# A change to a kernel

A Trainium2 kernel in raw Bass. Each change is traced through the code before it is run; then its result is given, and at the end why.

## The inputs

From the reference program:

~~~python
D_MODEL = 1024
BATCH = 1
SEQ = 512
DEPTH = 1
N_MIXERS = 3
NORM_EPS = 1e-6
RW_HEAD = 64
RW_HEADS = D_MODEL // RW_HEAD
RW_WIDTH = RW_HEADS * RW_HEAD
RW_DECAY_RANK = 64
RW_AAA_RANK = 64
RW_VRES_RANK = 32
RW_GN_EPS = 64e-5
SSD_EXPAND = 2
SSD_WIDTH = SSD_EXPAND * D_MODEL
SSD_HEAD = 64
SSD_HEADS = SSD_WIDTH // SSD_HEAD
SSD_GROUPS = 8
SSD_STATE = 128
SSD_CONV = 4
SSD_CHUNK = 128
SSD_CONV_DIM = SSD_WIDTH + 2 * SSD_GROUPS * SSD_STATE
SB_HEAD = 64
SB_HEADS = D_MODEL // SB_HEAD
SB_WIDTH = SB_HEADS * SB_HEAD
SB_BLOCK = 128
SB_SCALE = 1.0 / math.sqrt(SB_HEAD)
CTX_LEN = 256
GRID_W = 64
F_WIDTH = D_MODEL // 2
F_GROUPS = 4
F_GROUP_DIM = F_WIDTH // F_GROUPS
HEAD_DIM = 64
NA_WIDTH = D_MODEL - F_WIDTH
NA_HEADS = NA_WIDTH // HEAD_DIM
MIX_WIDTH = F_WIDTH + NA_WIDTH
IN_COLS = 2 * F_WIDTH + 4 * NA_WIDTH
WIN_ROWS_MAX = 8
WIN_COLS = 16
EPS = 1e-6
NEG_INF = -1e30
_drawn_inputs = setup_inputs
def setup_inputs(seed=0):
    out = dict(first_inputs(seed))
    for name, value in second_inputs(seed + 1).items():
        if name != "x":
            out[name + "_2"] = value
    return out
def setup_inputs(seed=0):
    import zlib
    import numpy as np
    out = dict(_drawn_inputs(seed))
    spreads = {}
    factors = {'l0_w_up': 5.234,
     'l0_k_k': 3.035,
     'l0_gn_b': 8.0,
     'norm_g_2': 7.303,
     'b_ada_2': 3.648,
     'q_norm_g_2': 8.0,
     'k_norm_g_2': 8.0,
     'rel_bias_2': 46.808}
    for name, (base, spread) in spreads.items():
        noise = np.random.default_rng([zlib.crc32(name.encode()), seed]).standard_normal(out[name].shape)
        drawn = base * np.exp(spread * noise) if base else spread * noise
        out[name] = __import__('jax').numpy.asarray(drawn.astype(out[name].dtype))
    for name, factor in factors.items():
        out[name] = (out[name] * factor).astype(out[name].dtype)
    return out
~~~

## The kernel

This version passes the check below. Parts that the changes do not touch are left out, as marked.

~~~python
import math
from contextlib import ExitStack
import numpy as np
import concourse.bass as bass
from concourse import mybir
T, D, P = 512, 1024, 128
KT, NT = D // P, T // P
PAIRS, HEADS, HD = 8, 16, 64
BLK = 16
LEVELS = 2
CH, NE = 64, T // 64
BATCHES, UNITS = 4, 16
# ... lines 13 to 16 left out
CTX, NAH, GW, GH = 256, 8, 64, 8
# ... lines 18 to 75 left out
def rwkv_then_grid_block(nc, x, vecs, consts, dft_t, near, w_in, w_up, a_up, w_out,
# ... lines 77 to 81 left out
    with stack:
# ... lines 83 to 288 left out
        qk_squared, qk_done = sem("qk_squared"), sem("qk_done")
# ... lines 290 to 343 left out
        ITEMS = [("ck", c) for c in range(4)] + [("kk", c) for c in range(4)] + [("q", c) for c in range(4)]
        V_TILES = (1, 2, 3, 5, 6, 0)
        PU = NT * NAH // 2
        BESIDE = [("g2", c) for c in (4, 5, 6, 7, 0, 1, 2, 3)] + [("f", c) for c in range(4)]
        A_PAIR = len(BESIDE) * 3 * KT // PU
        def begins(i):
            return i * 3 * KT // A_PAIR
        def ends(i):
            return ((i + 1) * 3 * KT - 1) // A_PAIR
        def beside_at(p, pair_of):
            return [i for i in range(len(BESIDE)) if pair_of(i) == p]
# ... lines 355 to 360 left out
        def _(pe):
# ... lines 362 to 694 left out
                    for t in range(2):
                        c = 2 * h + i
                        last = nc.tensor.transpose(o[:, i * 256 + t * P:i * 256 + (t + 1) * P],
                                                   CX[:, t, c * P:(c + 1) * P], ident)
                last.then_inc(bank_full[where["cT", h][0]], 1)
            items = []
            def head_norm(i):
                n = CTX if ITEMS[i][0] == "ck" else T
                pe.wait_ge(qk_squared, i + 1)
                o = next_bank(("ss", i))
                mm(o[:, 0:n], heads1, DTMP[i % 2][:, 0:n], start=True, stop=True)\
                    .then_inc(bank_full[where["ss", i][0]], 1)
            def xn_output(name, c):
                lo, hi = split_weights()
                o = next_bank((name, c))
                for k in range(KT):
                    if (name, c) == ("kk", 0):
                        pe.wait_ge(xn_split, k + 1)
                    last = split_product(o, lo, hi, XNLO[k][:, :], XNHI[k][:, :], k)
                full(last, (name, c))
            def qk_output(name, c, w, h):
                if name == "ck":
                    o = next_bank((name, c))
                    full(accumulate(o[:, 0:CTX], lambda k: w[:, k, h * P:(h + 1) * P], lambda k: CNT[:, k, :]),
                         (name, c))
                else:
                    xn_output(name, c)
                items.append((name, c))
                if len(items) > 1:
                    head_norm(len(items) - 2)
            project_y(1, 1)
            project_y(2, 1)
            turn_x1(0)
            project_y(3, 1)
            block_key[taken[0] - 1] = ("o", 3, 1)
            turn_x1(1)
            for h in range(4):
                stored(pe, ("cT", h))
            for nb in range(2):
                w = weights()
                for h in range(2):
                    qk_output("ck", 2 * nb + h, w, h)
                    if nb != h:
                        turn_x1(2 + nb)
            for t in range(NT):
                stored(pe, ("xT", t, 0))
                stored(pe, ("xT", t, 1))
            pe.wait_ge(pads_ready, 1)
            for nb in range(2):
                w = weights()
                for b3 in range(3):
                    o = next_bank(("vv", nb, b3))
                    for i, t in enumerate(V_TILES[2 * b3:2 * b3 + 2]):
                        oi = o[:, i * 256:(i + 1) * 256]
                        if t:
                            last = accumulate(oi, (lambda k: XNP[:, k, t * P:(t + 1) * P]) if t < 5 else
                                              (lambda k: CNT[:, k, (t - 5) * P:(t - 4) * P]), lambda k: w[:, k, :])
                            continue
                        for k in range(KT):
                            for h, at in ((0, 4 * P), (1, HD)):
                                last = mm(oi[side[h], :], XNP[:, k, at:at + HD], w[:, k, :], start=(k == 0),
                                          stop=(k == KT - 1), skip_group_check=True)
                    full(last, ("vv", nb, b3))
            for name in ("kk", "q"):
                for c in range(4):
                    qk_output(name, c, None, None)
            head_norm(len(items) - 1)
            def beside(p):
                for m in range(p * A_PAIR, (p + 1) * A_PAIR):
                    i, r = divmod(m, 3 * KT)
                    k, s = divmod(r, 3)
                    key = BESIDE[i]
                    if r == 0:
                        split_weights()
                        out_bank(key, 5 + i % 2)
                    slot = (taken[0] - 1) % 3
                    w, v = ((WHI, XNHI), (WHI, XNLO), (WLO, XNHI))[s]
                    last = mm(banks[5 + i % 2][:, :], w[slot][:, k * P:(k + 1) * P], v[k][:, :], start=(r == 0),
                              stop=(r == 3 * KT - 1))
                    if r == 3 * KT - 1:
# ... lines 775 to 780 stand in the diff
                for i in range(2):
                    mm(o[i][:, 0:WIN], q[i], KTP[rows[i], c, qt * P:qt * P + WIN], start=True, stop=True,
                       skip_group_check=True)
                for i in range(2):
                    mm(o[i][:, WIN:WIN + CTX], q[i], CK[rows[i], c, :], start=True, stop=True, skip_group_check=True)\
                        .then_inc(bank_full[where["s", 2 * p + i][0]], 1)
            def turn_probs(n):
                stored(pe, ("s", n))
                o = out_bank(("pt", n), 2 + n % 2)
                for i in range(4):
                    last = nc.tensor.transpose(o[:, i * P:(i + 1) * P], PB[n % 4][:, i * P:(i + 1) * P], ident)
                last.then_inc(bank_full[2 + n % 2], 1)
            def take_values(p):
                qt, c = divmod(p, NAH // 2)
                stored(pe, ("pt", 2 * p))
                stored(pe, ("pt", 2 * p + 1))
                b = 4 if qt % 2 == 0 else 7
                o = out_bank(("at", qt), b) if c == 0 else banks[b]
                for i in range(4):
                    t = qt + i if i < 2 else 3 + i
                    for h in range(2):
                        last = mm(o[HD * h:HD * h + HD, c * P:(c + 1) * P], VP[:, t, (2 * c + h) * HD:(2 * c + h + 1) * HD],
                                  PT[(2 * p + h) % 4][:, i * P:(i + 1) * P], start=(i == 0), stop=(i == 3),
                                  skip_group_check=True)
                last.then_inc(bank_full[b], 1) if c == NAH // 2 - 1 else last.then_inc(pv_done, 1)
            def turn_sums(qt):
                pe.wait_ge(sums_spread, qt + 1)
                o = out_bank(("rsum", qt), 2)
# ... lines 809 to 815 stand in the diff
            for p in range(PU + 2):
                if p < PU:
                    scores(p)
                if 1 <= p < PU + 1:
                    turn_probs(2 * p - 2)
                    turn_probs(2 * p - 1)
                if p >= 2:
                    take_values(p - 2)
                if p < PU:
                    beside(p)
                if p >= 5 and p % 4 == 1:
                    turn_sums(p // 4 - 1)
            cos128, sin128 = con("dft128")[:, 0:P], con("dft128")[:, P:2 * P]
            pe.wait_ge(folded, 4)
            for t in range(2):
                for i, (u, wave) in enumerate(((UE, cos128), (UO, sin128))):
                    o = next_bank(("uc", i, t))
                    for g in range(4):
                        last = mm(o[:, g * P:(g + 1) * P], u[:, g, t * P:(t + 1) * P], wave, start=True, stop=True)
                    last.then_inc(bank_full[where["uc", i, t][0]], 1)
            o = next_bank("uc256")
            for g in range(4):
                last = mm(o[0:1, g * P:(g + 1) * P], U256[:, g:g + 1], cos128, start=True, stop=True)
            last.then_inc(bank_full[where["uc256"][0]], 1)
            dft = weights()
            half = T // 2 + 1
            for g in range(4):
                o = next_bank(("yf", g))
                at = slice(g * P, (g + 1) * P)
                for t in range(2):
                    stored(pe, ("uc", 0, t))
                    mm(o[:, 0:half], UC[:, 0, t, at], dft[:, t, 0:half], start=(t == 0), stop=False)
                stored(pe, "uc256")
                mm(o[:, 0:half], UCS[:, at], dft[0:1, 2, 0:half], start=False, stop=True)
                for t in range(2):
                    stored(pe, ("uc", 1, t))
                    last = mm(o[:, half:T], UC[:, 1, t, at], dft[:, t, half:T], start=(t == 0), stop=(t == 1))
                full(last, ("yf", g))
            w = weights()
            for n in range(4):
                o = next_bank(("fo", n))
                for k in range(4):
                    stored(pe, ("yf", k))
                full(accumulate(o[:, :], lambda k: w[:, k, n * P:(n + 1) * P], lambda k: YF[:, k, :], 4), ("fo", n))
            for h in range(2):
                pe.wait_ge(gdiag_ready, h + 1)
                o = next_bank(("gx", h))
                full_ins = mm(o[:, :], con("ones"), GDIAG[h], start=True, stop=True)
                full_ins.then_inc(bank_full[where["gx", h][0]], 1)
            for nb in range(4):
                weights()
                slot = (taken[0] - 1) % 3
                for th in range(2):
                    o = next_bank(("z", nb, th))
                    if nb == 0 and th == 0:
                        pe.wait_ge(mx_split, 4)
                    if th == 0:
                        pe.wait_ge(w2_split, nb + 1)
                    for i in range(2):
                        at = slice((2 * th + i) * P, (2 * th + i + 1) * P)
                        for k in (4, 5, 6, 7, 0, 1, 2, 3):
                            if (nb, th, i) == (0, 0, 0) and k < 4:
                                pe.wait_ge(mx_split_d, k + 1)
                            wk = slice(k * 256, (k + 1) * 256)
                            oi = o[:, i * 256:(i + 1) * 256]
                            mm(oi, MXHI[k][:, at], W2HI[nb][:, wk], start=(k == 4), stop=False)
                            mm(oi, MXHI[k][:, at], W2LO[slot][:, wk], start=False, stop=False)
                            last = mm(oi, MXLO[k][:, at], W2HI[nb][:, wk], start=False, stop=(k == 3))
                    full(last, ("z", nb, th))
        @block.sync
        def _(sp):
            x_t = x.rearrange("(t p) n -> p t n", p=P)
            for t in range(NT):
                sp.dma_start(V[:, t, :], x_t[:, t, :]).then_inc(x_here[t], 16)
            for n, (src, k, w) in enumerate(stream):
                if n >= 3:
                    key = block_key[n - 3]
                    if isinstance(key, int):
                        sp.wait_ge(mods_block, key)
                    else:
# ... lines 896 to 919 left out
        def _(act):
# ... lines 921 to 1140 left out
            def root(i):
                n = CTX if ITEMS[i][0] == "ck" else T
                o = arrived(act, ("ss", i))
                if i >= 2:
                    act.wait_ge(qk_done, i - 1)
                q = ITEMS[i][0] == "q"
# ... lines 1147 to 1165 left out
            for i, key in enumerate(ITEMS):
# ... lines 1167 to 1182 left out
            root(len(ITEMS) - 1)
            def take_beside(i):
                name, c = BESIDE[i]
# ... lines 1186 to 1192 left out
            for p in range(PU + 1):
                for i in beside_at(p - 1, ends):
# ... lines 1195 to 1203 left out
                for i in beside_at(p + 2, begins):
# ... lines 1205 to 1230 left out
        def _(dve):
# ... lines 1232 to 1446 left out
            def head_dst(i):
                name, c = ITEMS[i]
                return {"q": QT[:, c, :], "kk": KTP[:, c, HD:HD + T], "ck": CK[:, c, :]}[name]
            def scale_heads(i):
                n = CTX if ITEMS[i][0] == "ck" else T
                stored(dve, ("ss", i))
                r = DROOT[i % 2][:, 0:n]
                own.own(nc.vector.reciprocal(r, r))
                stored(dve, ITEMS[i])
                TT(head_dst(i), head_dst(i), r, MUL).then_inc(qk_done, 1)
            def split_w(i):
                n = SPLIT_D[i]
                dve.wait_ge(weights_rounded, len(SPLIT_A) + i + 1)
                TT(WLO[n % 3][:, :], WR[n % 3][:, 0:1024], WHI[n % 3][:, :].bitcast(f32), SUB)\
                    .then_inc(weights_split_d, 1)
            for i, key in enumerate(ITEMS):
                n = CTX if key[0] == "ck" else T
                if i == 4:
                    for c in range(KT):
                        dve.wait_ge(xn_rounded, c + 1)
                        TT(XNLO[c][:, :], XNP[:, c, HD:HD + T], XNHI[c][:, :].bitcast(f32), SUB).then_inc(xn_split, 1)
                    split_w(0)
                    split_w(1)
                if i >= 4:
                    split_w(i - 4 + 2)
                dve.wait_ge(qk_squared, i + 1)
                g = VECS[:, VEC["q_gain"]:VEC["q_gain"] + 1] if key[0] == "q" else \
                    VECS[:, VEC["k_gain"]:VEC["k_gain"] + 1]
                free(TS(head_dst(i), arrived(dve, key)[:, 0:n], g, None, MUL), key)
                if i:
                    scale_heads(i - 1)
            scale_heads(len(ITEMS) - 1)
            def gate_beside(i):
                c = BESIDE[i][1]
                dve.wait_ge(gate2_tanh, i + 1)
                free(STT(GATE[:, c, :], GATE[:, c, :], 1.0, arrived(dve, ("g2", c))[:, :], ADD, MUL), ("g2", c))
            def fold(i):
                c = BESIDE[i][1]
                stored(dve, ("f", c))
                o = FIN
                for at, first, last in ((0, GH, GH + 251), (252, 1, 3)):
                    n = last - first + 1
                    mirror = T + GH - 1 - last if at == 0 else GH - last
                    a, b = o[:, first:first + n], turned_round(o[:, mirror:mirror + n])
                    TT(UE[:, c, at:at + n], a, b, ADD)
                    TT(UO[:, c, at:at + n], a, b, SUB)
                nc.vector.tensor_copy(UE[:, c, 255:256], o[:, 0:1])
                nc.vector.tensor_copy(U256[:, c:c + 1], o[:, 4:5]).then_inc(folded, 1)
            def spread_waves(g):
                dve.wait_ge(sines_out, g + 1)
                o = arrived(dve, ("yf", g))
                a, b = o[:, 1:T // 2], SINES[:, g, 1:T // 2]
                TT(YF[:, g, 1:T // 2], a, b, ADD)
                TT(turned_round(YF[:, g, T // 2 + 1:T]), a, b, SUB)
                free(nc.vector.tensor_copy(YF[:, g, 0:T // 2 + 1:T // 2], o[:, 0:T // 2 + 1:T // 2]), ("yf", g))
            def mask_scores(n):
                qt, h = divmod(n, NAH)
                o = arrived(dve, ("s", n))
                if n >= 4:
                    arrived(dve, ("pt", n - 4))
                if n >= 4:
                    stored(dve, ("s", n - 4))
                m = MXN[:, 2 * (n % 4):2 * (n % 4) + 1]
                m2 = MXN[:, 2 * (n % 4) + 1:2 * (n % 4) + 2]
                own.own(nc.vector.tensor_reduce(m, o[:, WIN:512], AX.X, MAX))
                own.own(nc.vector.tensor_tensor_reduce(
                    out=PB[n % 4][:, 0:WIN], in0=o[:, 0:WIN], in1=BM[:, (0, 1, 1, 2)[qt], h, :], scale=1.0, scalar=m,
                    op0=ADD, op1=MAX, accum_out=m2))
                TS(MXN2[:, n % 4:n % 4 + 1], m2, -1.0, None, MUL).then_inc(masked, 1)
            def copy_turned_probs(n):
                o = arrived(dve, ("pt", n))
                if n >= 4:
                    qt, c = divmod((n - 4) // 2, NAH // 2)
                    if c == NAH // 2 - 1:
                        arrived(dve, ("at", qt))
                    else:
                        dve.wait_ge(pv_done, qt * (NAH // 2 - 1) + c + 1)
                free(nc.vector.tensor_copy(PT[n % 4], o[:, :]), ("pt", n))
            def invert_sums(qt):
                stored(dve, ("s", NAH * qt + NAH - 1))
# ... lines 1527 to 1538 stand in the diff
                dst = MIX[:, 4:8, :].rearrange("p c (r col) -> p c col r", r=GH)[:, :, 16 * qt:16 * qt + 16, :]
                for i in range(4):
                    ins = STT(dst[:, i], o[:, i], 0.5, g[:, i], MUL, MUL)
# ... lines 1542 to 1555 stand in the diff
                    gate_out(p // 4 - 1)
                if 1 <= p < PU + 1:
                    copy_turned_probs(2 * p - 2)
                    copy_turned_probs(2 * p - 1)
                for i in beside_at(p + 1, begins):
                    if i >= 2:
                        split_w(8 + i)
            for g in range(4):
                spread_waves(g)
            for h in range(2):
                TT(GDIAG[h].rearrange("p (c n) -> p c n", c=4), ident.unsqueeze(1).broadcast_to([P, 4, P]),
                   MODS[:, 16 + 4 * h:20 + 4 * h, 0:1].broadcast_to([P, 4, P]), MUL).then_inc(gdiag_ready, 1)
            def split_mx(c):
                dve.wait_ge(mx_rounded, 4 + c + 1)
                TT(MXLO[c][:, :], MIX[:, c, :], MXHI[c][:, :].bitcast(f32), SUB).then_inc(mx_split_d, 1)
            for n in range(4):
                stored(dve, ("g2", n))
                o = arrived(dve, ("fo", n)).rearrange("p (r col) -> p r col", r=GH)
                free(STT(MIX[:, n, :].rearrange("p (r col) -> p r col", r=GH), o, 0.5,
                         GATE[:, n, :].rearrange("p (col r) -> p r col", r=GH), MUL, MUL), ("fo", n))
                if n:
                    split_mx(n - 1)
            split_mx(3)
            for h in range(2):
                free(nc.vector.tensor_copy(GX[:, 512 * h:512 * h + 512], arrived(dve, ("gx", h))[:, :]), ("gx", h))
            for i in range(8):
                nb, th = divmod(i, 2)
                if i == 0:
                    stored(dve, ("gx", 0))
                    stored(dve, ("gx", 1))
                o = arrived(dve, ("z", nb, th)).rearrange("p (j n) -> p j n", j=2)
                if i >= 4:
                    dve.wait_ge(out_stored[i % 4], 16)
                free(TT(OUTB[i % 4], o, GX[:, nb * 256:(nb + 1) * 256].unsqueeze(1).broadcast_to([P, 2, 256]), MUL),
                     ("z", nb, th))
        @block.gpsimd
        def _(pool):
            TT, TS = nc.gpsimd.tensor_tensor, nc.gpsimd.tensor_scalar
            own = Steps(pool, pool_steps)
            def split_w(i):
                n = SPLIT_A[i]
                pool.wait_ge(weights_rounded, i + 1)
                TT(WLO[n % 3][:, :], WR[n % 3][:, 0:1024], WHI[n % 3][:, :].bitcast(f32), SUB)\
                    .then_inc(weights_split, 1)
            for i in range(2 * KT):
                split_w(i)
            pool.wait_ge(vectors_ready, 1)
            for c in range(KT):
                pool.wait_ge(a_ready, c + 1)
                TS(KMOD, AB[:, c, :], vec("k_a", c), NKA[:, c:c + 1], MUL, ADD).then_inc(kmod_ready, 1)
                pool.wait_ge(kmod_ready, c + 1)
                stored(pool, ("k", c))
                own.own(TT(KB[:, c, :], KB[:, c, :], KMOD, MUL))
                stored(pool, ("r", c))
                if c:
                    pool.wait_ge(bonus_done, c)
                TT(RKT, KB[:, c, :], AR[:, 1, c, :], MUL).then_inc(rk_ready, 1)
                pool.wait_ge(decays_ready, c + 1)
                pool.wait_ge(rk_ready, c + 1)
                TT(KB[:, c, :], KB[:, c, :], E2, MUL).then_inc(kappa_ready, 1)
                if c >= 6:
                    split_w(2 * KT + c - 6)
            for c in range(2, KT):
                split_w(2 * KT + c)
            pool.wait_ge(kappa_ready, KT)
            TT(CST[:, 3:4], CST[:, 6:7], CST[:, 6:7], ADD).then_inc(pool_phase, 1)
            others_done(pool, 1, pool_phase)
            arrived(pool, "bonus")
            nc.gpsimd.memset(YL, 0.0).then_inc(y_zeroed, 1)
            blocks = con("blocks").rearrange("p (m n) -> p m n", n=BLK).unsqueeze(1)
            def expand(g):
                e, hb = ORDER[g]
                if e == 0:
                    pool.wait_ge(inv_back[hb], 128)
                if g >= 3:
                    pool.wait_ge(sa_ready, g - 2)
                x = XST[:, hb, :, :, e, :].rearrange("p s c n -> p (s c) n")
                TT(XS[:, g % 3].rearrange("p s c (m n) -> p (s c) m n", n=BLK),
                   x.unsqueeze(2).broadcast_to([P, 8, CH // BLK, BLK]),
                   blocks.broadcast_to([P, 8, CH // BLK, BLK]), MUL).then_inc(expanded, 1)
# ... lines 1636 to 1680 left out
            def spread_sums(qt):
                pool.wait_ge(sums_inverted, qt + 1)
                if qt:
                    arrived(pool, ("rsum", qt - 1))
                s = SUMS[:, 8 + 8 * qt:16 + 8 * qt].unsqueeze(2).broadcast_to([P, NAH, HD])
                nc.gpsimd.tensor_copy(RSUM.rearrange("p (h n) -> p h n", h=NAH), s).then_inc(sums_spread, 1)
            for qt in range(NT):
                spread_sums(qt)
# ... lines 1689 to 1739 left out
~~~

## The check

Each version is built for the chip and then run in the instruction-level simulator with its race detector on. The run must end, and the outputs must be finite and agree with the reference within bounds. A version can fail by a data race, a semaphore race, a deadlock, NaN or inf, wrong values, a read of memory that it has not written, or a refusal by the build. The simulator fills memory that was never written with NaN and refuses most reads of bytes that still belong to an earlier tile.

## Change 1, to the kernel above

~~~diff
--- before.py
+++ after.py
@@ -775,6 +775,8 @@
                         full(last, key)
             def scores(p):
                 qt, c = divmod(p, NAH // 2)
+                if qt == 0:
+                    pe.wait_ge(qk_done, 8 + c + 1)
                 o = [out_bank(("s", 2 * p + i), i) for i in range(2)]
                 rows = [slice(HD * i, HD * i + HD) for i in range(2)]
                 q = [QT[rows[i], c, qt * P:(qt + 1) * P] for i in range(2)]
@@ -809,7 +811,6 @@
                 for c in range(4):
                     last = nc.tensor.transpose(o[:, c * P:(c + 1) * P], RSUM[:, c * P:(c + 1) * P], ident)
                 last.then_inc(bank_full[2], 1)
-            pe.wait_ge(qk_done, len(ITEMS))
             for nb in range(2):
                 for b3 in range(3):
                     stored(pe, ("vv", nb, b3))
@@ -1527,12 +1528,13 @@
                 s1, s2 = SUMS[:, 8 + 8 * qt:16 + 8 * qt], SUMS[:, 40 + 8 * qt:48 + 8 * qt]
                 own.own(TT(s1, s1, s2, ADD))
                 nc.vector.reciprocal(s1, s1).then_inc(sums_inverted, 1)
-            def gate_out(qt):
+            def gate_sums(qt):
                 for c in range(4, 8):
                     stored(dve, ("g2", c))
                 r = arrived(dve, ("rsum", qt)).rearrange("p (c n) -> p c n", c=4)
                 ins = TT(RGATE, GATE[:, 4:8, qt * P:(qt + 1) * P], r, MUL)
                 free(ins, ("rsum", qt))
+            def gate_out(qt):
                 stored(dve, ("rsum", qt))
                 o = arrived(dve, ("at", qt)).rearrange("p (c col r) -> p c col r", c=4, r=GH)
                 g = RGATE.rearrange("p c (col r) -> p c col r", r=GH)
@@ -1542,14 +1544,20 @@
                     if i < 3:
                         own.did(ins)
                 free(ins, ("at", qt))
+            def took_beside(p):
+                for i in beside_at(p - 1, ends):
+                    gate_beside(i) if BESIDE[i][0] == "g2" else fold(i)
             own.did(nc.vector.memset(UO[:, :, 255:256], 0.0))
             dve.wait_ge(bm_ready, 1)
             for p in range(PU + 3):
+                if p >= 6 and p % 4 == 2:
+                    took_beside(p)
+                    gate_sums(p // 4 - 1)
                 if p < PU:
                     mask_scores(2 * p)
                     mask_scores(2 * p + 1)
-                for i in beside_at(p - 1, ends):
-                    gate_beside(i) if BESIDE[i][0] == "g2" else fold(i)
+                if p < 6 or p % 4 != 2:
+                    took_beside(p)
                 if p >= 4 and p % 4 == 0:
                     invert_sums(p // 4 - 1)
                 if p >= 6 and p % 4 == 2:
~~~

### Trace

1. Hunks in order.
- `scores` gains `pe.wait_ge(qk_done, 8 + c + 1)` when `qt == 0`. Operands are QT, KTP, CK; output banks 0 and 1.
- The PE's single `pe.wait_ge(qk_done, len(ITEMS))` (12) before the `vv` waits goes.
- On DVE, `gate_out` splits: `gate_sums` reads bank 2 (`rsum`), writes RGATE and frees; `gate_out` keeps the `at` part.
- `took_beside(p)` wraps the gate/fold loop. At p = 6, 10, 14, 18 it and `gate_sums` run before `mask_scores`.

2. Does the new wait cover every operand? ITEMS holds ck at 0..3, kk at 4..7, q at 8..11. `scale_heads(i)` ends with `.then_inc(qk_done, 1)`, in order of i, on DVE alone. The Trainium skill's PSUM page calls the VectorE queue strict FIFO and says engine-attached increments fire on completion. Value 9+c therefore means q c is scaled, and kk c (value 5+c) and ck c (value 1+c) with it. `divmod(p, 4)` gives p=0: 9, p=1: 10, p=2: 11, p=3: 12. From p=4 on the PE has passed 12. The KTP pads are covered by the earlier `pe.wait_ge(pads_ready, 1)`.

3. What else did the removed wait order? VP keeps its `stored(pe, ("vv", nb, b3))` loop. Banks 0 and 1 go through `out_bank`, and bank 5 in `beside(0)` too; its body is left out, but keys such as `ss` and `q` are released through `stored`/`free`. Matmuls write only PSUM, so early SBUF damage would need another engine to run ahead. DVE itself reaches `mask_scores` only after `scale_heads(11)`. ACT takes item 0 at its p=2, since `ends(0)` = 23//18 = 1, behind the p=0 and p=1 score work that consumes `masked`. The printed lines show no overtaking; ACT's and SP's reuse lines are left out.

4. Can the PE stall on the new wait? `head_norm(len(items) - 1)` is issued before `scores(0)`, so `ss` 11 is available and DVE can reach 12 without any score. `split_w(0..9)` on DVE is finished by item 11, which covers `beside(0)`. No cycle.

5. Is GATE ready at the first `gate_sums`? With A_PAIR = 288//16 = 18, `ends` for i = 0..11 is 1, 2, 3, 5, 6, 7, 9, 10, 11, 13, 14, 15. Channels 4..7 are i = 0..3, gated at DVE p = 2, 3, 4, 6. At p=6 `took_beside(6)` gates channel 7 first, and `stored(dve, ("g2", c))` then waits for its write.

6. Does p=6 deadlock before `mask_scores(12)`? `gate_beside(3)` needs ACT's take at the start of ACT p=6, thus PE `beside(5)`. That uses items 3 and 4; item 4 begins at 5 and DVE split it at p=4. `arrived(("rsum", 0))` needs `turn_sums(0)`, last in PE p=5: `sums_inverted` 1 came at DVE p=4, and bank 2's previous tenant `pt` 8 was copied at DVE p=5. PE p=5 needs scores through p=4 (`turn_probs(8)`, `(9)`) and `pt` 6, 7, copied at p=4. Nothing reaches for DVE p=6.

7. Later trips. p=10: item 6 from `beside(9)`; item 7, begun at 9, was split at p=8. p=14: fold of f 1 from `beside(13)`; item 10, begun at 13, was split at p=12, and fold 0 ran at p=12. rsum 1 and 2 come at PE p=9 and 13. p=18: `took_beside` is empty; rsum 3 comes at PE p=17, after `invert_sums(3)` and `pt` 30's copy at p=16. All earlier than the waiter.

8. Is RGATE overwritten early, or read stale? `gate_sums(1)` at p=10 follows `gate_out(0)` at p=6 on the same FIFO engine, with many waited steps between. `gate_out` opens with `stored(dve, ("rsum", qt))`, so the RGATE write has completed. Nothing else frees bank 2 between the two: `mask_scores` frees nothing.

9. Bank 2 against the PE: at PE p=6 `turn_probs(10)` takes bank 2 through `out_bank` after rsum's `free`, which now arrives earlier. `took_beside` runs exactly once per p: before the scores where p>=6 and p%4==2, else after. No gate or fold is lost or doubled.

10. Riskiest access: QT/KTP/CK read in `scores(0)` at value 9, closed by DVE's ordered `.then_inc(qk_done, 1)`. The remaining doubt is unseen `out_bank` bookkeeping and buffer sharing. Forecast: it should pass.

Verdict before the run: it passes the check (chance of passing: 89 in 100).

### Result

The version passed the check. It also gave the right result on a Trainium2 chip.

## Why change 1 passed

A near version deadlocked:

~~~text
DeadlockException: Deadlock detected!
simulate(): machine quiescent with 26 timeline(s) still parked — deadlock:
  core 0 I-4693: parked on SemWait { wait: SyncWait { sync_type: semaphore, id: 110, ant_name: Some("bank_free2"), wait_mode: sem_ge_imm, wait_value: Some(29), wait_reg: None }, receive_overhead_ns: 29 }
  core 0 I-5892: parked on SemWait { wait: SyncWait { sync_type: semaphore, id: 105, ant_name: Some("bank_full5"), wait_mode: sem_ge_imm, wait_value: Some(57), wait_reg: None }, receive_overhead_ns: 0 }
[cut]
~~~

From that version to this one:

~~~diff
--- before.py
+++ after.py
@@ -1545,14 +1545,18 @@
                         own.did(ins)
                 free(ins, ("at", qt))
+            def took_beside(p):
+                for i in beside_at(p - 1, ends):
+                    gate_beside(i) if BESIDE[i][0] == "g2" else fold(i)
             own.did(nc.vector.memset(UO[:, :, 255:256], 0.0))
             dve.wait_ge(bm_ready, 1)
             for p in range(PU + 3):
                 if p >= 6 and p % 4 == 2:
+                    took_beside(p)
                     gate_sums(p // 4 - 1)
                 if p < PU:
                     mask_scores(2 * p)
                     mask_scores(2 * p + 1)
-                for i in beside_at(p - 1, ends):
-                    gate_beside(i) if BESIDE[i][0] == "g2" else fold(i)
+                if p < 6 or p % 4 != 2:
+                    took_beside(p)
                 if p >= 4 and p % 4 == 0:
                     invert_sums(p // 4 - 1)
~~~

The easiest place to break is DVE's p = 6, where `gate_sums(0)` now stands ahead of `mask_scores(12)` and `mask_scores(13)`. It opens with `stored(dve, ("g2", c))` for c = 4..7. Channel 7 is BESIDE item 3; `ends(3)` = 95//18 = 5, so DVE itself frees it at p = 6, in `gate_beside(3)`. The added `took_beside(p)` runs that first. Its input comes from PE `beside(5)` through ACT, and `rsum` 0 comes from PE p = 5. Neither needs anything from DVE p = 6.

The near version called `gate_sums` first and gated channel 7 only after `mask_scores`. DVE, which executes its queue in order, would wait for an increment from its own later instruction. The message fits: the `bank_free2` wait is likely the PE in `turn_probs(10)`, held because `rsum` 0 in bank 2 is not freed, and the `bank_full5` wait is likely SP awaiting item 4, which `beside(6)` would finish. DVE's own wait is not in the printed part.

The deciding rule comes from the code: a wait placed ahead of its only producer on one in-order queue never ends. The PSUM page gives the strict FIFO.

The trace in hindsight. Steps 5 and 6 decided it: channel 7 is gated first at p = 6, and its producers need only DVE work through p = 5. Recounted: A_PAIR 18, PU 16, the `ends` list, items 4, 7 and 10 split at p = 4, 8 and 12, and `rsum` 1 to 3 at PE p = 9, 13 and 17 all stand. Step 10 named the QT/KTP/CK read as riskiest, while the near version broke at the order that step 5 examined. Step 3 rested partly on left-out ACT and SP lines, and step 10 left `out_bank` bookkeeping open. The pass settles both for the simulator, and the chip run gave the right result.

To carry over. When a consumer is moved earlier within a loop body on one in-order engine, list each wait it carries and find the trip in which that same engine produces the last one; the producer must stand ahead of it in that trip.
